# A change to a kernel

A Trainium2 kernel in raw Bass. Each change is traced through the code before it is run; then its result is given, and at the end why.

## The inputs

From the reference program:

~~~python
D_MODEL = 2048
BATCH = 1
SEQ = 256
DEPTH = 1
NSA_HEADS = 16
NSA_KV_GROUPS = 4
NSA_HEAD_DIM = 128
CMP_BLOCK = 32
CMP_STRIDE = 16
SEL_BLOCK = 64
SEL_TOPK = 16
WINDOW = 512
Q_BLOCK = 128
ROPE_THETA = 10000.0
FORCED_SCORE = 1.0e4
SSM_EXPAND = 2
SSM_D_INNER = SSM_EXPAND * D_MODEL
SSM_HEAD_DIM = 64
SSM_HEADS = SSM_D_INNER // SSM_HEAD_DIM
SSM_GROUPS = 8
SSM_STATE = 128
CONV_WIDTH = 4
SSD_CHUNK = 128
XBC_W = SSM_D_INNER + 2 * SSM_GROUPS * SSM_STATE
D_FF = 4 * D_MODEL
EPS = 1e-6
NEG_INF = -1e30
TINY = 1e-30
Q_W = NSA_HEADS * NSA_HEAD_DIM
KV_W = NSA_KV_GROUPS * NSA_HEAD_DIM
NSA_GATE_W = 3 * NSA_HEADS
IN_SIZES = (Q_W, KV_W, KV_W, KV_W, KV_W, KV_W, KV_W, NSA_GATE_W,
            SSM_D_INNER, XBC_W, SSM_HEADS, 2 * D_MODEL)
IN_W = sum(IN_SIZES)
kernel_name = "nsa_mamba2_gated_hybrid_block"
~~~

The reference program's inputs, by name, type and shape:

~~~text
x: float32 [1, 256, 2048]
positions: int32 [1, 256]
norm_mix_w: float32 [1, 2048]
w_in: float32 [1, 2048, 19568]
cmp_pos_k: float32 [1, 32, 128]
cmp_pos_v: float32 [1, 32, 128]
cmp_k_w1: float32 [1, 4096, 128]
cmp_k_w2: float32 [1, 128, 128]
cmp_v_w1: float32 [1, 4096, 128]
cmp_v_w2: float32 [1, 128, 128]
conv_w: float32 [1, 4, 6144]
conv_b: float32 [1, 6144]
dt_bias: float32 [1, 64]
a_log: float32 [1, 64]
ssm_d: float32 [1, 64]
ssm_norm_w: float32 [1, 4096]
w_proj_nsa: float32 [1, 2048, 2048]
w_proj_ssm: float32 [1, 4096, 2048]
w_out: float32 [1, 2048, 2048]
norm_mlp_w: float32 [1, 2048]
w_up: float32 [1, 2048, 8192]
w_down: float32 [1, 8192, 2048]
norm_final_w: float32 [2048]
~~~

## The kernel

This version passes the check below. Parts that the changes do not touch are left out, as marked.

~~~python
from contextlib import ExitStack
import numpy as np
import concourse.bass as bass
from concourse import mybir
F32 = mybir.dt.float32
F32R = mybir.dt.float32r
BF16 = mybir.dt.bfloat16
I32 = mybir.dt.int32
ALU = mybir.AluOpType
ACT = mybir.ActivationFunctionType
AX = mybir.AxisListType
ds = bass.ds
P = 128
S = 256
# ... lines 15 to 30 left out
KT = 16
# ... lines 32 to 84 left out
def build(nc, a, out):
    ctx = ExitStack()
    with ctx:
        def sb(name, shape, dt=F32, c=ctx):
            return c.enter_context(nc.sbuf_tensor(name, shape, dt))
        def sem(name):
            return ctx.enter_context(nc.semaphore(name))
        acc = [[ctx.enter_context(nc.psum_tensor(f"acc{i}{t}", [P, NC], F32)) for t in range(2)] for i in range(2)]
        TR = [ctx.enter_context(nc.psum_tensor(f"tr{b}", [P, NC], F32)) for b in range(2)]
        X6 = ctx.enter_context(nc.psum_tensor("x6", [P, NC], F32))
# ... lines 95 to 108 left out
        BCT = sb("BCT", [P, KT, S])
        H = BCT[:, :, :].rearrange("p a b -> p (a b)").rearrange("p (t n) -> p t n", t=2)
# ... lines 111 to 136 left out
        s_tr = sem("bank_transposed")
# ... lines 138 to 245 left out
        def load_group(sp, C, j, w, k0, c0):
# ... lines 247 to 249 left out
            sp.dma_start(raw[:, sl, :, :], w[:, ds(k0 + 2 * j, 2), ds(c0, NC)]).then_inc(s_raw[sl], 16)
        def load_chunk(sp, C, w, k0, c0):
            for j in range(8):
                load_group(sp, C, j, w, k0, c0)
# ... lines 254 to 264 left out
        def slots(eng, split, C, n, hooks, last=False):
            for s in range(n):
# ... lines 267 to 269 left out
                for h in hooks.get(s, ()):
                    h()
        def mm_chunk(pe, C, par, Lh, Ll, hooks, s0=0, need=None, n=NC):
            if not (isinstance(C, int) and C < 2):
                pe.wait_ge(s_acc, C - 1)
            for j in range(8):
                for (se, v) in (need or {}).get(j, ()):
                    pe.wait_ge(se, v)
                mm_group(pe, 8 * C + j, par, j, Lh, Ll, n)
                for h in hooks.get(s0 + j, ()):
# ... lines 280 to 324 left out
        def act_split_t(act, e, Lh, k0, wc=None, banks=None, sm=None, done=None, halves=(0, 1)):
            for b in halves:
                act.wait_ge(sm or s_tr, 2 * e + b + 1)
                for c in range(2):
                    ct = 2 * b + c
                    o = Lh[:, k0 + ct, :] if isinstance(k0, int) else Lh[:, ds(k0 + ct, 1), :]
                    src = (banks or TR)[b][:, c * S:(c + 1) * S]
                    if not isinstance(k0, int):
# ... lines 333 to 335 left out
        def dve_split_t(dve, e, Lh, Ll, k0, wc=None, banks=None, sa=None, done=None, halves=(0, 1)):
            for b in halves:
                dve.wait_ge(sa or s_tra, 2 * e + b + 1)
                for c in range(2):
                    ct = 2 * b + c
                    dyn = not isinstance(k0, int)
                    o = Ll[:, ds(k0 + ct, 1), :] if dyn else Ll[:, k0 + ct, :]
                    h = Lh[:, ds(k0 + ct, 1), :] if dyn else Lh[:, k0 + ct, :]
# ... lines 344 to 364 left out
        def tokens(L, k0, n=4):
            return L[:, k0:k0 + n, :].rearrange("p c (t a j) -> p (c t) a j", t=2, a=4)
        def act_split_s(act, n, Lh, k0, wc=None, later=0):
            act.wait_ge(s_sp[n % 2], 64 * (n // 2 + 1) + later)
            if wc is None:
                x = act.activation(tokens(Lh, k0), spread(n), ACT.Copy)
            else:
                for ct in range(4):
                    x = act.activation(tokens(Lh, k0 + ct, 1), spread(n, ct), ACT.Copy, scale=wc[:, ct:ct + 1])
            x.then_inc(s_tra, 2)
        def dve_split_s(dve, n, e, Lh, Ll, k0, wc=None):
            dve.wait_ge(s_tra, 2 * e + 2)
            if wc is None:
                x = dve.tensor_tensor(tokens(Ll, k0), spread(n), tokens(Lh, k0).bitcast(F32), ALU.subtract)
            else:
                for ct in range(4):
                    for t in range(2):
                        x = dve.scalar_tensor_tensor(tokens(Ll, k0 + ct, 1)[:, t, :, :], spread(n, ct)[:, t, :, :], wc[:, ct:ct + 1],
                                                     tokens(Lh, k0 + ct, 1)[:, t, :, :].bitcast(F32), ALU.mult, ALU.subtract)
            x.then_inc(s_trd, 1)
        XCT = sb("XCT", [P, 8, S])
# ... lines 386 to 389 left out
        early = BCT[:, :, :].rearrange("p a s -> p (a s)")
# ... lines 391 to 438 left out
        PBT = [BCT[:, 8:12, :].rearrange("p k s -> p (k s)")] * 9 + [TH.rearrange("p a s -> p (a s)")] * 3 + [V3[:, 0:2, :].rearrange("p n c -> p (n c)")] * 4
        PTS = [BCT[:, 12:16, :].rearrange("p k s -> p (k s)")] * 3 + [flat_y]
# ... lines 441 to 481 left out
        B1, B6, B7, B5 = TR[0], TR[1], X6, X7
        flat_th = TH.rearrange("p a s -> p (a s)")
        CBB = flat_th[:, 0:3 * P].rearrange("p (n l) -> p n l", n=3)
        ST = flat_th[:, NC:2 * NC]
# ... lines 486 to 743 left out
        def _(pe):
# ... lines 745 to 750 left out
            pe.transpose(X6[:, 0:16], NAT[0:16, 4, :], identf[0:16, 0:16]).then_inc(s_colp, 1)
# ... lines 752 to 764 left out
            def turn_columns():
                pe.wait_ge(s_small, 16 * N_SMALL)
                pe.wait_ge(s_colc, 1)
                for n, (r, c) in enumerate(((96, 16), (96, 112), (96, 208), (64, 304))):
                    x = pe.transpose(X6[:, c:c + r], NAT[0:r, n, :], identf[0:r, 0:r])
                x.then_inc(s_colp, 1)
            def turn_small():
                pe.wait_ge(s_smt, 1)
                pe.wait_ge(s_vcd, 1)
                for t in range(2):
                    x = pe.transpose(X6[:, SMALL * t:SMALL * (t + 1)], SMT[:, t * P:(t + 1) * P],
                                     identf[0:SMALL, 0:SMALL])
                x.then_inc(s_smt, 1)
            def cumsum():
# ... lines 779 to 781 left out
                pe.matmul(X6[:, 0:P], tri[:, :], da, start=True, stop=True)
                pe.matmul(X6[:, P:2 * P], ones[:, :], da, start=True, stop=True).then_inc(s_acs, 1)
# ... lines 784 to 796 left out
            def compress_k2():
# ... lines 798 to 800 left out
                pe.matmul(X6[0:NG * NCMP, 0:HD], HS[:, :], W2[:, 0, :], start=True, stop=True).then_inc(s_hid, 1)
            def compress_k3():
                pe.wait_ge(s_kcr, 1)
                n = NG * NCMP
                pe.transpose(X6[:, P:P + n], KCN[:, 0, :], identf[0:n, 0:n]).then_inc(s_hid, 1)
            def compress_v2():
                pe.wait_ge(s_hs, 2)
                pe.wait_ge(s_kcr, 2)
                for g in range(NG):
                    x = pe.matmul(X6[0:NCMP, HD * g:HD * (g + 1)], HS[:, NCMP * g:NCMP * (g + 1)], W2[:, 1, :],
# ... lines 811 to 828 left out
            def turn_cumsums():
                pe.wait_ge(s_dts, 3)
                for t in range(2):
                    x = pe.transpose(X6[0:SH, S + t * P:S + (t + 1) * P], ACS[:, t, :], identf[:, :])
# ... lines 833 to 835 left out
            def scores(i, r, e):
# ... lines 837 to 841 left out
                for p_, (Q, K) in enumerate(passes):
                    pe.matmul(X6[:, :], Q[:, n, P:S], K[:, :, 0:2 * P].rearrange("p k (b n) -> p b k n", b=2),
# ... lines 844 to 847 left out
                for p_, (Q, K) in enumerate(passes):
                    x = pe.matmul(X7[:, 0:S + CROW], Q[:, n, 0:P], K[:, 0, 0:2 * P + CROW], start=False, stop=(p_ == 2),
                                  skip_group_check=True)
                x.then_inc(s_sc, 1)
            def values(i, r, e):
                pe_event(pe, e)
                pe.wait_ge(s_stage, 5 * i + 5)
                pe.wait_ge(s_ps, 64 * (4 * i + r + 1))
                pt = PTS[i].rearrange("p (a b m j) -> p b m a j", a=4, b=2, m=4)
                for b in range(2):
                    pe.matmul(TR[0][:, 0:S], VSs[:, 0, b, :], pt[:, b, 0:2, :, :], start=(b == 0), stop=False,
                              skip_group_check=True)
                    x = pe.matmul(TR[0][:, P:S], VSs[:, 1, b, :], pt[:, b, 2, :, :], start=False, stop=False,
                                  skip_group_check=True)
                x.then_inc(s_tr, 1)
                pe.matmul(TR[0][:, 0:S].rearrange("p (t q) -> p t q", t=2), VCs[:, :], pt[:, :, 3, :, :], start=False, stop=True,
                          skip_group_check=True).then_inc(s_tr, 1)
            late = {}
            for i in range(0, NG):
                C, e = C_AT + 4 * i, E_AT + PER_AT * i
                hooks, late = late, {}
                hooks.setdefault(SL_Q, []).append(lambda i=i, e=e: pe_turn(pe, e + EQ, Y, [(s_rope, i + 3)]))
                if i == 3:
                    late.setdefault(SL_BC[i] % 32, []).append(lambda C=C, e=e: pe_turn(pe, e + EBC, XR, [(s_acc, C + 2)]))
                for r in range(4):
                    hooks.setdefault(SL_S[i][r], []).append(lambda i=i, r=r, e=e: scores(i, r, e + EQ))
                for r in range(4):
                    s = SL_S[i][r] + A_PV
                    (hooks if s < 32 else late).setdefault(s % 32, []).append(lambda i=i, r=r, e=e: values(i, r, e + EPV + r))
                for k in range(4):
                    mm_chunk(pe, C + k, (C_AT + k) % 2, LAh, LAl,
                             {s - 8 * k: v for s, v in hooks.items() if s // 8 == k})
            for i in range(0, 2):
                for k in range(2):
                    mm_chunk(pe, C_PA + 2 * i + k, (C_PA + k) % 2, LBh, LBl, {} if i or k else late, need={7: [(s_trd, E_X0 - 1)]})
            def scan_cb(g):
                pe.wait_ge(s_e3d, g + 1)
                BTg, CTg = BCT[:, g, :], BCT[:, g + 8, :]
                pe.transpose(X7[:, 2 * P:3 * P], BTg[:, 0:P], identf[:, :])
                for c in range(2):
                    x = pe.matmul(X7[:, c * P:(c + 1) * P], BTg[:, c * P:(c + 1) * P], CTg[:, c * P:(c + 1) * P],
                                  start=True, stop=True)
                x.then_inc(s_cb, 1)
            def scan_state(g):
                pe.wait_ge(s_cbc, g + 1)
                pe.wait_ge(s_xd, g + 1)
                pe.matmul(X7[:, :], CBB[:, 2, :], XDS[:, :], start=True, stop=True).then_inc(s_st, 1)
            def scan_y(c):
                for h in range(8):
                    x = pe.matmul(X7[:, h * SH:(h + 1) * SH], W[:, h, c, :],
                                  XDT[:, c, h * SH:(h + 1) * SH], start=True, stop=True)
                return x
            def channel_y(c):
                for h in range(8):
                    r = SH * (h % 2)
                    x = pe.matmul(X7[r:r + SH, P * (h // 2):P * (h // 2 + 1)], XDT[:, c, h * SH:(h + 1) * SH], W[:, h, c, :],
                                  start=True, stop=True, tile_position=(0, r))
                x.then_inc(s_yc, 1)
            def turn_channels(n):
                pe.wait_ge(s_yt, n)
                for ct in range(4):
                    x = pe.transpose(X7[:, ct * P:(ct + 1) * P], YT[:, ct * P:(ct + 1) * P], identf[:, :])
                return x
            def channel_y0(g):
                pe.wait_ge(s_stc, g + 1)
                pe.wait_ge(s_w, 2 * g + 1)
                channel_y(0)
            def channel_y1(g):
                pe.wait_ge(s_y0d, g + 1)
                pe.wait_ge(s_w, 2 * g + 2)
                channel_y(1)
            def turn_y0(g):
                turn_channels(2 * g + 1).then_inc(s_y0, 1)
            def turn_y1(g):
                pe.matmul(X6[:, :], BCT[:, g + 8, P:S], ST[:, :], start=True, stop=True)
                turn_channels(2 * g + 2).then_inc(s_ey, 1)
            def scan_y0(g):
                pe.wait_ge(s_stc, g + 1)
                pe.wait_ge(s_w, 2 * g + 1)
                scan_y(0).then_inc(s_y0, 1)
            def scan_y1(g):
                pe.wait_ge(s_y0d, g + 1)
                pe.wait_ge(s_w, 2 * g + 2)
                pe.matmul(X6[:, :], BCT[:, g + 8, P:S], ST[:, :], start=True, stop=True)
                scan_y(1).then_inc(s_ey, 1)
# ... lines 933 to 944 stand in the diff
                hooks[8] = hooks.get(8, []) + [lambda: pe_turn(pe, e, XR, [(s_acc, C + 1)])]
                for k in range(2):
                    mm_chunk(pe, C + k, (par + k) % 2, LAh, LAl, {s - 8 * k: v for s, v in hooks.items() if s // 8 == k})
            scan_iteration(C_X0, C_X0 % 2, E_X0)
            for i in range(0, 4):
                scan_iteration(C_L1 + 2 * i, C_L1 % 2, E_L1 + i, i)
            for i in range(0, 2):
                for k in range(2):
                    mm_chunk(pe, C_PB1 + 2 * i + k, (C_PB1 + k) % 2, LBh, LBl, {}, need={0: [(s_e3d, 4)], 6: [(s_e3d, 5)]})
            for i in range(0, 3):
                scan_iteration(C_L2 + 2 * i, C_L2 % 2, E_L2 + i, i + 4)
            hooks = scan_hooks(7)
            pe.wait_ge(s_acc, C_PB2 - 1)
            for s, (c, j) in enumerate(PAIR):
                if s == 6:
                    pe.wait_ge(s_acc, C_PB2)
                if s == 12:
                    pe.wait_ge(s_e3d, 9)
                mm_group(pe, 8 * C_PB2 + s, (C_PB2 + c) % 2, j, LBh, LBl)
                for h in hooks.get(s, ()):
                    h()
            for n in range(2, 4):
                mm_chunk(pe, C_PB2 + n, (C_PB2 + n) % 2, LBh, LBl, {})
            for n in range(4):
                mm_chunk(pe, C_WO + n, (C_WO + n) % 2, LAh, LAl, {}, need={6: [(s_trd, E_PB2 + 4)]})
            def mlp_group(g, par, j, Lh, Ll, t_first=(False, False), last=False):
                sl = g % RING
                pe.wait_ge(s_lo, g + 1)
                for kk in range(2):
                    k = 2 * j + kk
                    for t in range(2):
                        o = acc[par][t][:, :]
                        xh, xl = Lh[:, k, t * P:(t + 1) * P], Ll[:, k, t * P:(t + 1) * P]
                        wh, wl = hi[:, sl, kk, :], lo[:, sl, kk, :]
                        pe.matmul(o, xh, wh, start=(kk == 0 and t_first[t]), stop=False)
                        pe.matmul(o, xh, wl, start=False, stop=False)
                        x = pe.matmul(o, xl, wh, start=False, stop=(last and kk == 1))
                x.then_inc(s_mm, 1)
            def mlp_chunk(g, par, Lh, Ll, need):
                for j in range(8):
                    for (se, v) in need.get(j, ()):
                        pe.wait_ge(se, v)
                    mlp_group(g + j, par, j, Lh, Ll, t_first=(j == 0, j == 0), last=(j == 7))
            def product(o, xh, xl, g, kk, start, stop):
                sl = g % RING
                pe.matmul(o[:, :], xh, hi[:, sl, kk, :], start=start, stop=False)
                pe.matmul(o[:, :], xh, lo[:, sl, kk, :], start=False, stop=False)
                return pe.matmul(o[:, :], xl, hi[:, sl, kk, :], start=False, stop=stop)
            def seven_products(g, u, p0, p1):
                def rows(t, k):
                    return LAh[:, 2 * u + k, t * P:(t + 1) * P], LAl[:, 2 * u + k, t * P:(t + 1) * P]
                def sums(n):
                    return LSh[:, n - 1, u * P:(u + 1) * P], LSl[:, n - 1, u * P:(u + 1) * P]
                one, two = u == 0, u == PAIRS - 1
                pe.wait_ge(s_lo, g + 1)
                product(B1, *rows(0, 0), g, 0, one, two)
                product(acc[p0][0], *rows(0, 1), g, 1, False, two).then_inc(s_mm, 1)
                pe.wait_ge(s_lo, g + 2)
                product(acc[p1][0], *sums(4), g + 1, 1, False, False).then_inc(s_mm, 1)
                pe.wait_ge(s_lo, g + 3)
                product(B5, *sums(1), g + 2, 0, one, two)
                product(B7, *sums(3), g + 2, 1, one, two).then_inc(s_mm, 1)
                pe.wait_ge(s_lo, g + 4)
                product(B6, *sums(2), g + 3, 0, one, two)
                product(acc[p0][1], *rows(1, 1), g + 3, 1, False, two).then_inc(s_mm, 1)
            def four_blocks(i, q):
# ... lines 1011 to 1048 left out
        def _(act):
# ... lines 1050 to 1088 left out
            def gates_dt():
                act.wait_ge(s_smt, 2)
                act.activation(SM[:, 0, :], X6[:, 0:SMALL], ACT.Copy, scale=RSX[:, 0:1])
# ... lines 1092 to 1101 left out
            def copy_cumsums():
                act.wait_ge(s_att, 1)
                act.activation(ACST, X6[0:SH, S:2 * S], ACT.Copy).then_inc(s_atc, 1)
# ... lines 1105 to 1130 left out
            def exps(n):
# ... lines 1132 to 1134 left out
                for k in range(4):
                    b = k % 2
                    o = probs(k)
                    src = X6[:, S * b:S * (b + 1)] if k < 2 else X7[:, P * b:P * (b + 1)]
# ... lines 1139 to 1153 left out
            def conv(e, m):
                act.wait_ge(s_cw, 2 * m + 2)
                act.wait_ge(s_xs, m + 1)
                for b in range(2):
                    act.wait_ge(s_tr, 2 * e + b + 1)
                    act.activation(TH[:, 2 * b:2 * b + 2, :], TR[b][:, :].rearrange("p (a s) -> p a s", a=2), ACT.Copy)
                    for c in range(2):
                        ct = 2 * b + c
                        x = act.activation(XC[:, ct, :], TR[b][:, c * S:(c + 1) * S], ACT.Identity,
                                           scale=CWs[:, 3, ct:ct + 1], bias=CWs[:, 4, ct:ct + 1])
                    x.then_inc(s_tra, 1)
                    act.drain().then_inc(s_cva, 1)
                act.drain().then_inc(s_trd, 1)
# ... lines 1167 to 1174 left out
                                   scale=CWs[:, 3, ct:ct + 1], bias=CWs[:, 4, ct:ct + 1])
                act.drain().then_inc(s_cva, 2)
            def conv_tanh(m):
                act.wait_ge(s_cvp, m + 2)
                act.activation(TH[:, :, :], XC[:, :, :], ACT.Tanh).then_inc(s_ct, 1)
            def gate_first(C, par, G, c0):
                take(C, par, G[:, 0, ds(c0, NC)], func=ACT.Tanh, scale=RSX[:, 2:3])
            def gate_second(C, G, c0):
                act.wait_ge(s_acc, C + 1)
                act.activation(G[:, 1, ds(c0, NC)], G[:, 1, ds(c0, NC)], ACT.Tanh, scale=0.5).then_inc(s_gt, 1)
            act.drain().then_inc(s_ex, 1)
            act.wait_ge(s_ato, 16)
            late = {}
            for i in range(NG):
                C, e = C_AT + 4 * i, E_AT + PER_AT * i
                hk, late = late, {}
                for s, f in ((7, lambda C=C: take(C, C_AT % 2, XR[:, 0, :])),
                             (SL_Q, lambda i=i, e=e: query_high(i, e + EQ)),
                             (15, lambda C=C: take(C + 1, (C_AT + 1) % 2, XR[:, 0, :])),
                             (SL_BC[i], lambda e=e, i=i: conv(e + EBC, i) if i == 3 else conv_spread(i)),
                             (SL_BC[i] + 4, lambda i=i: conv_tanh(i)),
                             (23, lambda C=C, i=i: gate_first(C + 2, C_AT % 2, GA, NC * i)),
                             (24, lambda C=C, i=i: gate_second(C + 2, GA, NC * i)),
                             (31, lambda C=C, i=i: gate_first(C + 3, (C_AT + 1) % 2, GB, NC * i)),
                             (31, lambda C=C, i=i: gate_second(C + 3, GB, NC * i))):
                    h = hk if s < 32 else late
                    h[s % 32] = h.get(s % 32, []) + [f]
                for r in range(4):
                    n, s0 = 4 * i + r, SL_S[i][r]
                    for s, f in ((s0 + A_EXP, lambda n=n: exps(n)), (s0 + A_MUL, lambda n=n: scale_probs(n)),
                                 (s0 + A_PV, lambda n=n, e=e, r=r, i=i: head_out(n, e + EPV + r))):
                        h = hk if s < 32 else late
                        h[s % 32] = h.get(s % 32, []) + [f]
                slots(act, split_hi, C, 32, hk)
            for i in range(2):
                slots(act, split_hi, C_PA + 2 * i, 16, {} if i else late)
            def take_z(C, par, t):
                take(C, par, ZR[:, 0, :])
                act.wait_ge(s_acc, C + 1)
                act.activation(ZT[:, :, :], ZR[:, :, :], ACT.Tanh, scale=0.5).then_inc(s_zt, 1)
            def token_rows(g):
                act.wait_ge(s_xsp, 64 * g + 64)
                v = XS.rearrange("p (a t c i) -> p t c a i", a=4, t=2, c=4)
                for t in range(2):
                    x = act.activation(XTOK[:, t, :].rearrange("p (c a i) -> p c a i", c=4, a=4), v[:, t, :, :, :], ACT.Copy)
                x.then_inc(s_xt, 1)
            def scan_exp(g, c):
                act.wait_ge(s_na, g + 1)
                act.wait_ge(s_row, 16 * g + 16)
                for h in range(8):
                    act.activation(W[:, h, c, :], W[:, h, c, :], ACT.Relu, bias=NAs[:, c, h:h + 1], scale=-1.0)
                act.drain()
                act.activation(W[:, :, c, :], W[:, :, c, :], ACT.Exp, scale=-1.0).then_inc(s_dx, 1)
            def scan_state(g):
                act.wait_ge(s_st, g + 1)
                act.activation(ST[:, :], X7[:, :], ACT.Copy).then_inc(s_stc, 1)
            def scan_squares(g):
                act.wait_ge(s_yg, g + 1)
                for t in range(2):
                    act.activation(ZT[:, t, :], Y[:, t, :], ACT.Square, accum_out=SS[:, t:t + 1]).then_inc(s_ss, 1)
            def scan_norm(g):
                act.wait_ge(s_pow, g + 3)
                for t in range(2):
                    x = act.activation(Y[:, t, :], Y[:, t, :], ACT.Copy, scale=RS[:, t:t + 1])
                act.drain().then_inc(s_yn, 1)
            def scan_split(g, k0):
# ... lines 1241 to 1252 stand in the diff
                act.activation(YT[:, :], X7[:, :], ACT.Copy).then_inc(s_yt, 1)
            def take_x(C, par, g):
                if g is not None:
                    act.wait_ge(s_zg, g + 1)
                take(C, par, XR[:, 0, :])
# ... lines 1258 to 1264 stand in the diff
            scan_iteration(C_X0, C_X0 % 2, E_X0, 4)
            for i in range(4):
                scan_iteration(C_L1 + 2 * i, C_L1 % 2, E_L1 + i, 5 + i, i, 4 * i)
            with act.Fori(0, 2) as i:
                slots(act, split_hi, C_PB1 + 2 * i, 16, {})
            for i in range(3):
                scan_iteration(C_L2 + 2 * i, C_L2 % 2, E_L2 + i, 9 + i, i + 4, 4 * i)
            hk = scan_hooks(7, 12)
            slots(act, split_hi, C_PB2, 16, hk)
            slots(act, split_hi, C_PB2 + 2, 8, {3: [lambda: act_split_s(act, 0, LAh, 0)], 6: [lambda: act_split_s(act, 1, LAh, 4)]})
            slots(act, split_hi, C_PB2 + 3, 8, {5: [lambda: act_split_s(act, 2, LAh, 8)]})
            def residual_squares(C, n):
                act.wait_ge(s_acc, C + 1)
                for t in range(2):
                    act.activation(XC[:, 2 * t:2 * t + 2, :].rearrange("p a s -> p (a s)"), H[:, t, NC * n:NC * (n + 1)],
                                   ACT.Square, accum_out=SS2[:, t, n:n + 1]).then_inc(s_ss, 1)
            for n in range(4):
                w = COLS[:, CN2 + 4 * n - 4:CN2 + 4 * n]
                slots(act, split_hi, C_WO + n, 8,
                      {4 + (n > 0): [lambda: act_split_s(act, n + 3, LBh, 4 * n - 4, w) if n else act_split_s(act, 3, LAh, 12)], 7: [lambda: residual_squares(C_WO + n, n)]})
            def first_rows(g, par):
                act.wait_ge(s_pow, 11)
                act.wait_ge(s_mm, g)
                act.activation(XR[:, 0, :], acc[par][0][:, :], ACT.Relu, scale=RS[:, 2:3]).then_inc(s_xa, 1)
            def square_rows(n):
                act.wait_ge(s_acc, C_MLP + 8 * (n // 4) + n % 4 + 1)
                act.activation(Y[:, :, :], XR[:, :, :], ACT.Square).then_inc(s_sq, 1)
            def split_tile(i, x):
                kind, c, u, d = TILES[i][x]
                g, sl = G_MLP + PHASE * i + x, x % RING
                act.wait_ge(s_mm, g - RING + 1)
                if kind in "pq":
                    act.wait_ge(s_wt, 4 * PAIRS * i + PAIRS * (c - 4) + 2 * u + (1 if kind == "p" else 2))
                    act.activation(hi[:, sl, :, :], TQ[:, int(kind == "q"), :, :], ACT.Copy).then_inc(s_hi, 1)
                else:
                    act.wait_ge(s_raw[d % RING], 16 * (2 * C_MLP + 16 * i + d // RING + 1))
                    k0 = 1 if kind == "b" else 0
                    act.activation(hi[:, sl, k0:2, :], raw[:, d % RING, k0:2, :], ACT.Copy).then_inc(s_hi, 1)
            def copy_first(u, done):
                act.wait_ge(s_mm, done)
                if u:
                    act.wait_ge(s_ux, u)
                act.activation(U2, B1[:, :], ACT.Copy).then_inc(s_uc, 1)
            def row_sums(i):
                act.wait_ge(s_sf, 2 * i + 1)
                act.activation(LSh[:, :, 0:S], SF, ACT.Copy).then_inc(s_sfh, 1)
            def third_row_sums(i):
                act.wait_ge(s_sf, 2 * i + 2)
                act.activation(LSh[:, :, S:3 * P], SF2, ACT.Copy).then_inc(s_sfh, 1)
            def phase_slots(i, hk):
                n = PHASE if i != LAST else PHASE - QUAD + TWO
                for s in range(n):
                    x = s + LEAD
                    if x < n:
                        split_tile(i, x)
                    elif i != LAST:
                        split_tile(i + 1, x - n)
                    for h in hk.get(s, ()):
                        h()
            def mlp(i, first=False):
                g, e = G_MLP + PHASE * i, E_MLP + 4 * i
                hk = {}
                for k in range(4):
                    hk[8 * k + 7] = [lambda k=k: first_rows(g + 8 * k + 8, (C_MLP + k) % 2), lambda k=k: square_rows(4 * i + k)]
                    hk[8 * k + 11 + k // 3] = [lambda k=k: act_split_s(act, 8 + k, LAh, 4 * k, later=128 * i)]
                hk[14] = [lambda: row_sums(i)]
# ... lines 1331 to 1359 left out
        def _(dve):
# ... lines 1361 to 1380 left out
            dve.tensor_copy(COLS[:, 0:16], X6[:, 0:16])
# ... lines 1382 to 1393 left out
            def columns():
                dve.wait_ge(s_colp, 2)
                dve.tensor_copy(COLS[:, 16:CCB], X6[:, 16:CCB])
                dve.tensor_copy(COLS[:, CPK:CPK + 64], X6[:, CPK:CPK + 64])
                dve.tensor_scalar(COLS[:, CCB:CPK], X6[:, CCB:CPK], 0.5, None, ALU.mult)
# ... lines 1399 to 1425 left out
            def gates_dt():
                dve.wait_ge(s_sma, 1)
                dve.tensor_scalar(SM[:, 1, :], X6[:, SMALL:2 * SMALL], RSX[:, 1:2], None, ALU.mult).then_inc(s_smd, 1)
# ... lines 1429 to 1462 left out
            def cumsums():
                dve.wait_ge(s_acs, 1)
                dve.tensor_copy(ACS[:, :, :].rearrange("p t h -> p (t h)"), X6[:, 0:P])
                dve.drain()
                dve.tensor_tensor(DST[:, :], X6[:, P:P + SH], ACS[:, 0, :], ALU.subtract).then_inc(s_dts, 1)
# ... lines 1468 to 1483 left out
            def key_rope():
                n = NG * NCMP
                dve.wait_ge(s_hid, 2)
                dve.tensor_scalar(KCN[:, 0, :], X6[0:n, 0:HD], 0.5, None, ALU.mult)
# ... lines 1488 to 1494 left out
            def key_copy():
                dve.wait_ge(s_hid, 3)
                dve.tensor_copy(KG[:, :, 0, 2 * P:2 * P + NCMP], X6[:, P:P + NG * NCMP].rearrange("p (g j) -> p g j", g=NG))
                dve.drain()
                dve.tensor_tensor(KCL[:, :, 0:NCMP], X6[:, P:P + NG * NCMP].rearrange("p (g j) -> p g j", g=NG),
                                  KG[:, :, 0, 2 * P:2 * P + NCMP].bitcast(F32), ALU.subtract).then_inc(s_kcr, 1)
            def value_copy():
                dve.wait_ge(s_hid, 5)
                dve.tensor_scalar(VCB[:, :, :].rearrange("p g d -> p (g d)"), X6[0:NCMP, :], 0.5, None, ALU.mult).then_inc(s_vcd, 1)
# ... lines 1504 to 1539 left out
            def maxima(n):
                dve.wait_ge(s_sc, n + 1)
                for b in range(2):
                    dve.tensor_tensor_reduce(X6[:, S * b:S * (b + 1)], X6[:, S * b:S * (b + 1)], M2[:, :], 1.0, NEG * 2, ALU.add, ALU.max, MX[:, b:b + 1])
# ... lines 1544 to 1610 left out
            dve.drain().then_inc(s_cvp, 1)
            dve.drain().then_inc(s_e3d, 1)
            late = {}
            for i in range(NG):
                C, e = C_AT + 4 * i, E_AT + PER_AT * i
                hk, late = late, {}
                for s, f in ((7, lambda C=C: take_rope(C, C_AT % 2, C + 1)),
                             (SL_Q, lambda i=i, e=e: query_low(i, e + EQ)),
                             (15, lambda C=C: take(C + 1, (C_AT + 1) % 2, XR[:, 1, :], C + 2)),
                             (SL_BC[i] + 1, lambda i=i: taps(i, 1)), (SL_BC[i] + 2, lambda i=i: taps(i, 2)),
                             (SL_BC[i] + 3, lambda i=i: taps(i, 3)),
                             (15, lambda i=i: turn_bc() if i < 3 else None),
                             (SL_BC[i] + 5, lambda i=i: dve.wait_ge(s_ps, 64 * 9) if i == 2 else None),
                             (SL_BC[i] + 5, lambda i=i: conv_out(i, BCT[:, 4 * i:4 * i + 4, :])),
                             (23, lambda C=C, i=i: take(C + 2, C_AT % 2, GA[:, 1, NC * i:NC * (i + 1)], C + 3)),
                             (27, lambda i=i: gate_out(GA, NC * i, 2 * i)),
                             (31, lambda C=C, i=i: take(C + 3, (C_AT + 1) % 2, GB[:, 1, NC * i:NC * (i + 1)], C + 4)),
                             (31, lambda i=i: gate_out(GB, NC * i, 2 * i + 1))):
                    h = hk if s < 32 else late
                    h[s % 32] = h.get(s % 32, []) + [f]
                for r in range(4):
                    n, s0 = 4 * i + r, SL_S[i][r]
                    for s, f in ((s0 + A_MAX, lambda n=n: maxima(n)), (s0 + A_SUM, lambda n=n: factors(n)),
                                 (s0 + A_TURN, lambda n=n: turn_probs(n)),
                                 (s0 + A_PV, lambda n=n, e=e, r=r, i=i: head_out(n, e + EPV + r))):
                        h = hk if s < 32 else late
                        h[s % 32] = h.get(s % 32, []) + [f]
                slots(dve, split_lo, C, 32, hk)
            def mult_gate(C, par, cols):
                dve.wait_ge(s_mm, 8 * C + 8)
                for t in range(2):
                    x = dve.tensor_tensor(GA[:, t, cols], acc[par][t][:, :], GA[:, t, cols], ALU.mult)
                x.then_inc(s_acc, 1)
            for i in range(2):
                C = C_PA + 2 * i
                hk = {} if i else late
                hk[7] = hk.get(7, []) + [lambda: mult_gate(C, C_PA % 2, ds(2 * NC * i, NC))]
                hk[15] = [lambda: mult_gate(C + 1, (C_PA + 1) % 2, ds(2 * NC * i + NC, NC))]
                slots(dve, split_lo, C, 16, hk)
            def scan_w(g, c):
                dve.wait_ge(s_dx, 2 * g + c + 1)
                for hb in range(2):
                    v = W[:, 4 * hb:4 * hb + 4, c, :]
                    x = dve.tensor_tensor(v, v, CBB[:, c, :].unsqueeze(1).broadcast_to([P, 4, P]), ALU.mult)
                x.then_inc(s_w, 1)
            def scan_split(g, k0):
                dve.wait_ge(s_pg, g + 1)
                dve_split_t(dve, g, LBh, LBl, k0, NWs, banks=(X6, X7), sa=s_e3a, done=s_e3d)
            def scan_first(g):
                dve.wait_ge(s_cb, g + 1)
                dve.tensor_tensor(CBB[:, 0:2, :], X7[:, 0:2 * P].rearrange("p (c l) -> p c l", c=2),
                                  tri[:, :].unsqueeze(1).broadcast_to([P, 2, P]), ALU.mult)
                dve.tensor_copy(CBB[:, 2, :], X7[:, 2 * P:3 * P]).then_inc(s_cbc, 1)
                dve.drain()
            def scan_y0(g):
                dve.wait_ge(s_y0, g + 1)
                dve.wait_ge(s_xdd, 2 * g + 2)
                dve.wait_ge(s_zg, g + 1)
                dve.tensor_tensor(Y[:, 0, :], X7[:, :], XD[:, 0, :], ALU.add).then_inc(s_y0d, 1)
            def scan_y1(g):
                dve.wait_ge(s_ey, g + 1)
                YO = XDT[:, 0, :]
                dve.tensor_tensor(heads8(YO), heads8(X6[:, :]),
                                  EA1[:, ds(8 * g, 8)].unsqueeze(2).broadcast_to([P, 8, SH]), ALU.mult)
                dve.tensor_tensor(Y[:, 1, :], X7[:, :], XD[:, 1, :], ALU.add)
                dve.drain()
                dve.tensor_tensor(Y[:, 1, :], Y[:, 1, :], YO, ALU.add)
# ... lines 1678 to 1684 stand in the diff
            def scan_inputs(g):
                dve.wait_ge(s_xt, g + 1)
                for c in range(2):
                    dve.tensor_tensor(heads8(XDT[:, c, :]), heads8(XTOK[:, c, :]),
                                      DT[:, c, 8 * g:8 * g + 8].unsqueeze(2).broadcast_to([P, 8, SH]), ALU.mult)
                dve.drain()
                dve.tensor_tensor(heads8(XDS[:, :]), heads8(XDT[:, 0, :]),
                                  DST[:, 8 * g:8 * g + 8].unsqueeze(2).broadcast_to([P, 8, SH]), ALU.mult).then_inc(s_xd, 1)
            def turn_rows(m):
                dve.drain()
                for h in range(2):
                    x = dve.transpose(TB[:, :].rearrange("p (b t c i) -> p c t b i", b=4, t=2, c=4)[:, 2 * h:2 * h + 2, :, :, :],
                                      XC[:, 2 * h:2 * h + 2, :].rearrange("p c (t j b) -> p c t b j", t=2, b=4))
                x.then_inc(s_xb, 1)
            def take_x(C, par, xa, g):
                if g is not None:
                    dve.wait_ge(s_zg, g + 1)
                take(C, par, XR[:, 1, :], xa)
            def scan_iteration(C, par, m, xa, g=None, k0=None):
                hk = scan_hooks(g, k0) if g is not None else {}
                hk[7] = [lambda: take_x(C, par, xa + 1, g)] + hk.get(7, [])
                hk[9] = [lambda: taps(m, 1)] + hk.get(9, [])
                hk[10] = hk.get(10, []) + [lambda: taps(m, 2)]
                hk[11] = hk.get(11, []) + [lambda: taps(m, 3)]
                hk[12] = [lambda: conv_out(m, XC[:, :, :])] + hk.get(12, [])
                hk[13] = [lambda: turn_rows(m)] + hk.get(13, [])
                hk[15] = [lambda: take(C + 1, (par + 1) % 2, ZR[:, 1, :], xa + 2)]
                slots(dve, split_lo, C, 16, hk)
            def add_gated(groups, par, cols, o, T):
                dve.wait_ge(s_mm, groups)
                for t in range(2):
                    x = dve.tensor_tensor(T[:, t, :], acc[par][t][:, :], GB[:, t, cols], ALU.mult)
                x.then_inc(s_acc, 1)
                dve.drain()
                return dve.tensor_tensor(GA[:, :, cols] if o is None else o[:, :, :], GA[:, :, cols], T[:, 0:2, :], ALU.add)
            scan_iteration(C_X0, C_X0 % 2, 4, XA_X0)
            for i in range(4):
                scan_iteration(C_L1 + 2 * i, C_L1 % 2, 5 + i, XA_X0 + 2 + 2 * i, i, 4 * i)
            with dve.Fori(0, 2) as i:
                C = C_PB1 + 2 * i
                slots(dve, split_lo, C, 16, {7: [lambda: add_gated(8 * C + 8, C_PB1 % 2, ds(2 * NC * i, NC), None, PT)],
                                             15: [lambda: add_gated(8 * C + 16, (C_PB1 + 1) % 2, ds(2 * NC * i + NC, NC), None, PT)]})
            for i in range(3):
                scan_iteration(C_L2 + 2 * i, C_L2 % 2, 9 + i, XA_X0 + 10 + 2 * i, i + 4, 4 * i)
            def merge(n, groups):
                add_gated(groups, (C_PB2 + n) % 2, slice(NC * n, NC * n + NC), MG[n % 2], MG[n % 2])
            def turn_merged(n):
                dve.drain()
                turn_blocks(dve, n, MG[n % 2])
            hk = scan_hooks(7, 12)
            hk[13] = [lambda: merge(0, 8 * C_PB2 + 14)]
            hk[14] = [lambda: turn_merged(0)]
            hk[15] = [lambda: merge(1, 8 * C_PB2 + 16)]
            slots(dve, split_lo, C_PB2, 16, hk)
            slots(dve, split_lo, C_PB2 + 2, 8, {0: [lambda: turn_merged(1)], 3: [lambda: dve_split_s(dve, 0, E_PB2, LAh, LAl, 0)],
                                                6: [lambda: dve_split_s(dve, 1, E_PB2 + 1, LAh, LAl, 4)],
                                                7: [lambda: merge(2, 8 * C_PB2 + 24), lambda: turn_merged(2)]})
            slots(dve, split_lo, C_PB2 + 3, 8, {5: [lambda: dve_split_s(dve, 2, E_PB2 + 2, LAh, LAl, 8)],
                                                7: [lambda: merge(3, 8 * C_PB2 + 32), lambda: turn_merged(3)]})
            def add_residual(C, par, n):
                dve.wait_ge(s_mm, 8 * C + 8)
                for t in range(2):
                    x = dve.tensor_tensor(H[:, t, NC * n:NC * (n + 1)], acc[par][t][:, :], H[:, t, NC * n:NC * (n + 1)], ALU.add)
                x.then_inc(s_acc, 1)
            def turn_residual(n):
                dve.drain()
# ... lines 1751 to 1776 left out
            def split_tile(i, x):
# ... lines 1778 to 1793 left out
                k0 = 1 if kind == "b" else 0
                src = TQ[:, int(kind == "q"), :, :] if kind in "pq" else raw[:, d % RING, k0:2, :]
                dve.tensor_tensor(lo[:, sl, k0:2, :], src, hi[:, sl, k0:2, :].bitcast(F32), ALU.subtract).then_inc(s_lo, 1)
# ... lines 1797 to 1852 left out
            def phase_slots(i, hk):
                n = PHASE if i != LAST else PHASE - QUAD + TWO
                for s in range(n):
# ... lines 1856 to 1860 left out
                    for h in hk.get(s, ()):
                        h()
            def mlp(i, before, first=False):
# ... lines 1864 to 1869 left out
                hk[15] = hk.get(15, []) + [lambda: row_sums_low(i)]
# ... lines 1871 to 1933 left out
~~~

## The check

Each version is built for the chip and then run in the instruction-level simulator with its race detector on. The run must end, and the outputs must be finite and agree with the reference within bounds. A version can fail by a data race, a semaphore race, a deadlock, NaN or inf, wrong values, a read of memory that it has not written, or a refusal by the build. The simulator fills memory that was never written with NaN and refuses most reads of bytes that still belong to an earlier tile.

## Change 1, to the kernel above

~~~diff
--- before.py
+++ after.py
@@ -933,12 +933,13 @@
             def scan_turn_y(g):
                 pe_turn(pe, None, Y, [(s_yn, g + 1)], banks=(X6, X7), sm=s_e3)
             def scan_hooks(g):
-                hooks = {0: [lambda: scan_cb(g)], 4: [lambda: scan_state(g)]}
+                hooks = {0: [lambda: scan_cb(g)]}
                 if g == 7:
-                    hooks.update({5: [lambda: scan_y0(g)], 6: [lambda: scan_y1(g)], 10: [lambda: scan_turn_y(g)]})
+                    hooks.update({4: [lambda: scan_state(g)], 5: [lambda: scan_y0(g)], 6: [lambda: scan_y1(g)],
+                                  10: [lambda: scan_turn_y(g)]})
                 else:
-                    hooks.update({5: [lambda: channel_y0(g)], 6: [lambda: turn_y0(g)], 7: [lambda: channel_y1(g)],
-                                  8: [lambda: turn_y1(g)], 12: [lambda: scan_turn_y(g)]})
+                    hooks.update({5: [lambda: scan_state(g)], 6: [lambda: channel_y0(g)], 7: [lambda: turn_y0(g)],
+                                  8: [lambda: channel_y1(g)], 9: [lambda: turn_y1(g)], 13: [lambda: scan_turn_y(g)]})
                 return hooks
             def scan_iteration(C, par, e, g=None):
                 hooks = scan_hooks(g) if g is not None else {}
@@ -1241,12 +1242,13 @@
                 act.wait_ge(s_pg, g + 1)
                 act_split_t(act, g, LBh, k0, NWs, banks=(X6, X7), sm=s_e3, done=s_e3a)
             def scan_hooks(g, k0):
-                hooks = {1: [lambda: token_rows(g), lambda: scan_exp(g, 0)], 2: [lambda: scan_exp(g, 1)], 4: [lambda: scan_state(g)]}
+                hooks = {1: [lambda: token_rows(g), lambda: scan_exp(g, 0)], 2: [lambda: scan_exp(g, 1)]}
                 if g == 7:
-                    hooks.update({7: [lambda: scan_squares(g)], 8: [lambda: scan_norm(g)], 10: [lambda: scan_split(g, k0)]})
+                    hooks.update({4: [lambda: scan_state(g)], 7: [lambda: scan_squares(g)], 8: [lambda: scan_norm(g)],
+                                  10: [lambda: scan_split(g, k0)]})
                 else:
-                    hooks.update({5: [lambda: copy_channels(2 * g + 1)], 7: [lambda: copy_channels(2 * g + 2)], 9: [lambda: scan_squares(g)],
-                                  10: [lambda: scan_norm(g)], 12: [lambda: scan_split(g, k0)]})
+                    hooks.update({5: [lambda: scan_state(g)], 6: [lambda: copy_channels(2 * g + 1)], 8: [lambda: copy_channels(2 * g + 2)],
+                                  10: [lambda: scan_squares(g)], 11: [lambda: scan_norm(g)], 13: [lambda: scan_split(g, k0)]})
                 return hooks
             def copy_channels(n):
                 act.wait_ge(s_yc, n)
@@ -1258,7 +1260,7 @@
             def scan_iteration(C, par, e, m, g=None, k0=None):
                 hk = scan_hooks(g, k0) if g is not None else {}
                 hk[7] = [lambda: take_x(C, par, g)] + hk.get(7, [])
-                hk[8] = [lambda: conv(e, m)]
+                hk[8] = hk.get(8, []) + [lambda: conv(e, m)]
                 hk[12] = hk.get(12, []) + [lambda: conv_tanh(m)]
                 hk[15] = [lambda: take_z(C + 1, (par + 1) % 2, m)]
                 slots(act, split_hi, C, 16, hk)
@@ -1678,7 +1680,7 @@
                 dve.drain()
                 dve.scalar_tensor_tensor(Y[:, :, :], Y[:, :, :], 0.5, ZT[:, :, :], ALU.mult, ALU.mult).then_inc(s_yg, 1)
             def scan_hooks(g, k0):
-                a, b, c = (5, 6, 10) if g == 7 else (6, 8, 13)
+                a, b, c = (5, 6, 10) if g == 7 else (7, 9, 14)
                 return {0: [lambda: scan_first(g)], 1: [lambda: scan_inputs(g)],
                         2: [lambda: scan_w(g, 0)], 3: [lambda: scan_w(g, 1)], a: [lambda: scan_y0(g)], b: [lambda: scan_y1(g)],
                         c: [lambda: scan_split(g, k0)]}
~~~

### Trace

1. The diff, in order.
 - PE `scan_hooks`, g<7: `scan_state` moves 4→5, `channel_y0` 5→6, `turn_y0` 6→7, `channel_y1` 7→8, `turn_y1` 8→9, `scan_turn_y` 12→13. It touches X6, X7, ST, CBB, YT, s_st, s_yc, s_y0, s_ey and s_e3. The g==7 hooks keep their slots.
 - ACT `scan_hooks`, g<7: `scan_state` 4→5, `copy_channels` 5,7→6,8, `scan_squares` 9→10, `scan_norm` 10→11, `scan_split` 12→13. It touches ST, YT, ZT, Y, SS and LBh.
 - ACT `scan_iteration`: `conv(e, m)` is appended to slot 8 instead of replacing it. It touches TR, TH, XC, s_tra, s_cva and s_trd.
 - DVE `scan_hooks`, g<7: `scan_y0` 6→7, `scan_y1` 8→9, `scan_split` 13→14.

2. Is any hook lost by dictionary assignment? On ACT, slot 7 is `[take_x] + hk.get(7)`, slot 8 now keeps `copy_channels(2g+2)` followed by `conv`, slot 12 appends `conv_tanh`, and slot 15 is overwritten but nothing of g<7 stands there. On DVE, slot 7 is `take_x, scan_y0`, slot 9 is `taps(m,1), scan_y1`, slot 13 is `turn_rows`, slot 14 is `scan_split`, and slot 15 is overwritten while empty. On PE, slot 8 is `channel_y1, pe_turn`, slot 9 is `turn_y1`, slot 13 is `scan_turn_y`. All hooks survive.

3. Can the chain wait on itself? Take g=0.
 - PE slot 5, `scan_state`, waits s_cbc≥1 (DVE slot 0) and s_xd≥1 (DVE slot 1). ACT slot 5 copies X7 to ST and raises s_stc to 1.
 - PE slot 6, `channel_y0`, waits s_stc≥1 and s_w≥1 (DVE slot 2), and raises s_yc to 1. ACT slot 6 copies to YT, raising s_yt to 1.
 - PE slot 7, `turn_y0`, waits s_yt≥1 and raises s_y0 to 1. DVE slot 7 first runs `take_x`, which needs chunk C's groups. PE issued group 7 before that hook, so this is available. Then `scan_y0` raises s_y0d to 1.
 - PE slot 8, `channel_y1`, waits s_y0d≥1 and s_w≥2, and raises s_yc to 2. ACT slot 8 runs `copy_channels(2)`, raising s_yt to 2, then `conv`.
 - PE slot 8 then runs `pe_turn` on s_acc≥C+1, supplied by DVE slot 7. PE slot 9 waits s_yt≥2.
 No cycle appears in these. Had `conv` stayed in front of `copy_channels`, its s_tr wait would still be for a transpose that PE issues without waiting for s_yt≥2. The split lead and ring lines are left out, but producers and consumers sit in equal or adjacent slots, as before.

4. X7 between its users: `scan_state` writes X7, ACT reads it and s_stc gates `channel_y0`; s_yt gates `turn_y0`; s_y0d gates `channel_y1`; s_yt≥2g+2 gates the second turn. Every overwrite is still behind a completion semaphore of the reader. Closed.

5. The relative order on PE did change in one place. Before, slot 8 held `[turn_y1, pe_turn]`, because `hooks[8] = hooks.get(8, []) + [lambda: pe_turn(...)]`. Now `pe_turn` comes at the end of slot 8 and `turn_y1` in slot 9. What did the old order protect? `turn_y1` starts with `pe.matmul(X6[:, :], BCT[:, g + 8, P:S], ST[:, :], ...)`, with no wait in front of it. `pe_turn` raises s_tr, on which `conv` waits: `act.wait_ge(s_tr, 2 * e + b + 1)`.

6. Where does ST live? `flat_th = TH.rearrange("p a s -> p (a s)")`, `CBB = flat_th[:, 0:3 * P]` and `ST = flat_th[:, NC:2 * NC]`. TH has four rows of S=256 columns, 1024 in all, and NC is 512. ST is therefore columns 512..1023, which is TH[:, 2:4, :].

7. What does `conv` write? `act.activation(TH[:, 2 * b:2 * b + 2, :], TR[b]..., ACT.Copy)`. For b=0 that is columns 0..511, covering CBB (0..383). For b=1 it is TH[:, 2:4, :], columns 512..1023: exactly ST.

8. Run iteration g=0 in the new order. PE issues `channel_y1(0)`, then the transposes of XR into TR[0] and TR[1], raising s_tr to 2e+1 and 2e+2. It next does group 9's products (waiting on s_lo) and only then the matmul reading ST. ACT, after `copy_channels(2)`, enters `conv`: at s_tr≥2e+2 it writes TR[1] into ST's bytes. Its other waits are s_cw≥2m+2 and s_xs≥m+1, whose producers are left out. Does anything make ACT wait for the slot-9 ST matmul? That matmul's first signal is s_ey, raised after the later transposes, and ACT's `conv` does not wait on it. Its effect on DVE, `scan_y1`, comes after `taps(m,1)` in slot 9, which itself follows `conv`. The printed lines order nothing between the ST read and the TH write.

9. Could PE's read be guaranteed first? The Trainium skill's architecture overview says engines run in parallel and synchronize only through semaphores. PE program order puts the read after the s_tr increments, so s_tr no longer proves the read done. In the old order the skill's TensorE page, which has matmuls complete in program order, made s_tr≥2e+1 imply that the ST matmul had finished. That implication is now gone. On many schedules the write also lands first, since group 9's twelve or so products precede the read, giving X6 a state product with convolution inputs in it.

10. Is CBB hurt too? `scan_w` reads it in DVE slots 2 and 3, and PE `scan_state` reads it in slot 5, both before PE's slot-8 `pe_turn` (through s_w for `scan_w`). Closed by s_w≥2g+2 in `channel_y1`.

11. Remaining moves. ZT: `scan_squares` writes it in slot 10 and `take_z` in slot 15, both on ACT, after s_yg, with the `act.drain()` of `scan_norm` between them. Y: `scan_turn_y` waits s_yn≥g+1, from `scan_norm` in slot 11. X6/X7 at the end: the next `scan_cb` waits s_e3d, raised by DVE's slot-14 split. XDT[:,0,:] is overwritten by `scan_y1` after s_ey, which follows `channel_y0`. These hold.

12. Weighing: no deadlock and no build rule is touched. The fault is the ACT write of TH[:, 2:4, :] against the PE read of ST, unordered in every iteration with g<7. Wrong values would follow from the same overlap, but with the race detector on, the unordered pair is expected to be reported first.

Verdict before the run: it fails with a data race (chance of passing: 4 in 100).

### Result

The version failed with a data race.

~~~text
RaceCondition: Single-core race (core 0)
WRITE(XCT) without proper synchronization with prior op READ(XCT) which is PE instruction #3321, but this WRITE is only synchronized with PE instructions through #3308.
Prior Instruction I-6096 :  PE Matmult out=[dt.float32@x6_set:[[512, 128], [1, 512]]] in=[dt.float32@XCT_set+1536:[[2048, 128], [1, 512]], dt.float32@BCT_set+2176:[[4096, 128], [1, 128]]] start_tensor_calc=True stop_tensor_calc=True tile_size=(128, 128) tile_position=(0, 0) 
Current Instruction I-13692 : ACT Activation wait:S[bank_transposed]>=58 out=[dt.float32@XCT_set+1536:[[2048, 128], [1, 512]]] in=[dt.float32@tr1_set:[[512, 128], [1, 512]], 0, 1, 0] func=ActivationFunctionType.Copy 
~~~

## Trying a fix

Steps 5 to 9 found it: PE #3321 is `turn_y1`'s read of `ST`, and ACT's `conv` writes the same XCT bytes after `bank_transposed`>=58, which covers PE only through #3308. The X6 matmul must precede `pe_turn`; the end of `channel_y1` supplies that without `turn_y1`'s s_yt wait.

~~~diff
--- before.py
+++ after.py
@@ -917,8 +917,8 @@
                 pe.wait_ge(s_w, 2 * g + 2)
                 channel_y(1)
+                pe.matmul(X6[:, :], BCT[:, g + 8, P:S], ST[:, :], start=True, stop=True)
             def turn_y0(g):
                 turn_channels(2 * g + 1).then_inc(s_y0, 1)
             def turn_y1(g):
-                pe.matmul(X6[:, :], BCT[:, g + 8, P:S], ST[:, :], start=True, stop=True)
                 turn_channels(2 * g + 2).then_inc(s_ey, 1)
             def scan_y0(g):
~~~

The `ST` read now precedes `pe_turn` in slot 8, so both s_tr increments imply it is complete. `channel_y0` has already waited for `ST`, and for g≥1 `scan_cb`'s s_e3d wait has freed X6. `scan_y1` still waits for the later s_ey. No wait or count is added. The remaining risk is another fault in the shifted tail, where left-out Pool or DMA lines may matter; it looks small. Chance of passing: 88 in 100.

The patched version passed the check.

The run confirms the order that the patch restores; the patched version was not run on a chip. It cures the fault and keeps the later slots, except that the `ST` matmul returns to slot 8. "The X6 matmul must precede `pe_turn`" is too strong: a wait on s_ey in front of `conv` would order the pair too, though whether it avoids a deadlock rests on the left-out split lead.

## Why change 1 failed

The deciding rule is in the code and the message: an increment covers only what was issued before it. In the passing kernel `hooks[8] = hooks.get(8, []) + [...]` put `turn_y1` before the transposes that raise `s_tr`, so in-order completion made `conv`'s wait cover the read. A chip could be harmed, since the Trainium skill says engines order themselves only through semaphores: ACT may overwrite ST before PE reads it (not run).

The trace in hindsight. The verdict before the run was right, and by the real cause. Steps 5 to 8 decided it, and the message settles the pair.

Step 3 is false in "producers and consumers sit in equal or adjacent slots". `scan_first` in DVE slot 0 feeds `scan_state` in PE slot 5, and `scan_w(g, 0)` in slot 2 feeds `channel_y0` in slot 6: five and four slots apart.

Step 8's claim that `taps(m,1)` "itself follows `conv`" rests on left-out lines. So do the "twelve or so products" of step 9, though 3321 − 3308 = 13 fits twelve products and then the `ST` matmul. Step 9's "On many schedules the write also lands first" was not shown by any run.

To carry over. When a hook moves to a later slot, check each read and write in it against increments that now come before it on the same engine, and resolve aliases such as ST inside TH to see whom those increments release.
